# A change to a kernel

A Trainium2 kernel in raw Bass. Each change is traced through the code before it is run; then its result is given, and at the end why.

## The inputs

From the reference program:

~~~python
D_MODEL = 1024
BATCH = 1
SEQ = 128
DEPTH = 2
DEC_BATCH = 1
DEC_SEQ = 1024
PAST_LEN = 256
GRID_W = 64
HG_HEADS = 4
HG_DK = 64
HG_DV = 64
HG_QK = HG_HEADS * HG_DK
HG_W = HG_HEADS * HG_DV
DA_HEADS = 4
DA_DQK = 64
DA_DV = 2 * DA_DQK
DA_QK = 2 * DA_HEADS * DA_DQK
DA_W = DA_HEADS * DA_DV
HY_W = D_MODEL - HG_W - DA_W
HY_ORDER = 2
HY_SHORT = 3
HY_POS_EMB = 33
HY_HIDDEN = 64
HY_SHORT_DECAY_PCT = 0.3
HY_LONG_DECAY_PCT = 1.5
HY_TARGET = 1e-2
N_EXPERTS = 16
EC_CAPACITY_FACTOR = 2
D_FF_EXPERT = 1024
N_MOD = 6
CHUNK = 32
Q_BLOCK = 128
ROPE_BASE = 10000.0
NORM_EPS = 1e-6
IN_SIZES = (HG_QK, HG_QK, HG_QK, HG_W, HG_W, DA_QK, DA_QK, DA_W, (HY_ORDER + 1) * HY_W)
D_IN = 3 * HG_QK + 2 * HG_W + 2 * DA_QK + DA_W + (HY_ORDER + 1) * HY_W
kernel_name = 'hybrid_diffusion_step'
F32 = jnp.float32
~~~

The reference program's inputs, by name, type and shape:

~~~text
x_prompt: float32 [1, 128, 1024]
x_sample: float32 [1, 1024, 1024]
c: float32 [1, 1024]
cache_diff_k: float32 [1, 2, 4, 2, 256, 64]
cache_diff_v: float32 [1, 2, 4, 256, 128]
state_hgrn: float32 [1, 2, 2, 4, 64, 64]
c_ctx: float32 [1024]
norm_g: float32 [2, 2, 1024]
final_norm_g: float32 [1024]
w_mod: float32 [2, 1024, 6144]
b_mod: float32 [2, 6144]
w_in: float32 [2, 1024, 3584]
w_out: float32 [2, 1024, 1024]
hgrn_lb_logits: float32 [2, 2, 256]
hgrn_norm_g: float32 [2, 64]
diff_lambda: float32 [2, 4, 64]
diff_subln_g: float32 [2, 128]
hy_conv_w: float32 [2, 3, 768]
hy_conv_b: float32 [2, 768]
hy_filt_w1: float32 [2, 33, 64]
hy_filt_b1: float32 [2, 64]
hy_filt_w2: float32 [2, 64, 64]
hy_filt_b2: float32 [2, 64]
hy_filt_w3: float32 [2, 64, 1024]
hy_filt_freq: float32 [2, 2, 64]
hy_skip: float32 [2, 2, 256]
w_router: float32 [2, 1024, 16]
w_gate: float32 [2, 16, 1024, 1024]
w_up: float32 [2, 16, 1024, 1024]
w_down: float32 [2, 16, 1024, 1024]
~~~

## The kernel

This version passes the check below. Parts that the changes do not touch are left out, as marked.

~~~python
import math
from contextlib import ExitStack, contextmanager
import numpy as np
import concourse.bass as bass
from concourse import mybir
F32 = mybir.dt.float32
U32 = mybir.dt.uint32
I32 = mybir.dt.int32
ALU = mybir.AluOpType
ACT = mybir.ActivationFunctionType
AX = mybir.AxisListType
P = 128
# ... lines 13 to 15 left out
TOK = LAT + CTX
NT = TOK // P
# ... lines 18 to 23 left out
DQ = 64
# ... lines 25 to 28 left out
E = 16
# ... lines 30 to 34 left out
LEVELS = [64, 32, 16, 8, 4, 2, 1]
# ... lines 36 to 51 left out
        if i + 1 == len(numbers) or numbers[i + 1] != n + 1:
            nc.sync.sem_clear(range(numbers[first], n + 1))
            first = i + 1
@contextmanager
def stage(nc, m, *names):
    with ExitStack() as ctx:
        sems = {n: ctx.enter_context(nc.semaphore(f"{n}_{m.turn % 2}")) for n in names if n[:3] != "sw_"}
        sems.update({n: m.sw_sems[n] for n in names if n[:3] == "sw_"})
        soft = [n for n in names if n[:3] == "sw_"]
        clear(nc, m.used)
        m.held.close()
        with nc.Block(no_gpsimd_drain=not soft) as block:
            yield block, sems
        if soft:
            nc.gpsimd.dma_reset()
            nc.all_engine_barrier()
        m.used = [s.num for s in sems.values()]
        m.turn += 1
        m.held = ctx.pop_all()
W_ORDER = [1, 2, 0, 3, 11, 12, 13, 9, 10, 4, 5, 6, 7, 8]
TOK_BLOCKS = (3, 4, 9, 10)
def projection_pieces():
    out = []
    for slot, b in enumerate(W_ORDER):
        if b in TOK_BLOCKS:
            out += [(slot, b, 0, t) for t in range(NT)]
        else:
            out += [(slot, b, jj, q) for jj in range(2) for q in range(TOK // TC)]
    return out
PIECES = projection_pieces()
def end_of(b, jj=1):
    return max(p for p, x in enumerate(PIECES) if x[1] == b and x[2] <= jj) + 1
def w_in_block(m, l, slot):
    return m.d["w_in"][l].rearrange("(k p) (b n) -> b p k n", p=P, n=256)[W_ORDER[slot]]
def project_and_recur(nc, m, l):
    lb = m.lb
    NL = len(LEVELS) + 2
    HG_NAMES = ("loaded", "dve_small", "act_small", "softplus_x", "logsig", "keys_made", "diff", "softplus_d", "act_step",
                "gate_step", "scanned", "state_loaded", "rest", "from_a", "from_rest", "queries", "keys", "transposed",
                "keys_taken", "decay", "update", "chained", "s_stored", "s_cleared", "mask_loaded", "att_cleared",
                "span", "cleared", "weight", "operand", "plain", "scores", "placed", "out_done", "out_taken", "g_loaded",
                "step", "root", "out_ready", "hg_turned", "hg_kept")
    PR_NAMES = ("w_loaded0", "w_loaded1", "done", "taken", "hy_stored0", "hy_stored1", "av_stored0", "av_stored1",
                "av_stored2", "av_stored3")
    AT_NAMES = ("tables_loaded", "keys_loaded", "values_loaded", "lambda_loaded", "shuffled", "turned", "kept",
                "k_turned", "k_taken", "kv_stored", "lam_step", "lam_exp", "roped")
    T1 = [m.qe[:, i] for i in range(4)]
    T2 = [m.ke_t.rearrange("p c i n -> p (c i n)")[:, i * TOK:(i + 1) * TOK] for i in range(4)]
    T3 = [m.A.rearrange("p i c n -> p (i c n)")[:, i * TOK:(i + 1) * TOK] for i in range(4)]
    f = [m.fk[:, i] for i in range(4)]
    steps = [[(0, n), (1, LT - 1 - n)] for n in range(LT - 1)] + [[(0, LT), (1, LT)]]
    seq = []
    for ct in range(2):
        seq += [(ct, d, lev) for d in range(2) for lev in range(len(LEVELS))]
        seq += [(ct, 1, lev) for lev in range(len(LEVELS), NL)]
    ops = [sum(lev < len(LEVELS) for _, _, lev in seq[:n + 1]) for n in range(len(seq))]
    NS = len(seq)
    FIRST_HY = end_of(3)
    AT_LEVELS = FIRST_HY + 10
    with_piece = [n for n in range(NS) if n % 4 != 3 or n in (15, 31)]
    assert len(with_piece) == end_of(10) - AT_LEVELS
    def A(i, off):
        return m.A[:, i, :, off:off + P]
    def end(i):
        return m.A[:, i, :, P:P + 1].to_broadcast([P, NT, P])
    def tiles(x):
        return x.rearrange("p (c t) -> p c t", t=P)
# ... lines 119 to 126 stand in the diff
    with stage(nc, m, *HG_NAMES, *PR_NAMES, *AT_NAMES) as (block, s):
        @block.sync
        def _(sp):
            sp.dma_start(lb[:, 0:8], m.d["lb_logits"]).then_inc(s["loaded"], 16)
            sp.dma_start(m.lay[:, :], m.d["layer_const"][l].partition_broadcast(P)).then_inc(s["loaded"], 16)
            sp.dma_start(m.lamv[:, :], m.d["diff_lambda"][l].partition_broadcast(P)).then_inc(s["lambda_loaded"], 16)
            sp.dma_start(m.mask[:, :, :, :], m.d["hg_mask"]).then_inc(s["mask_loaded"], 16)
            sp.dma_start(m.hg_gain[:, :], m.d["hgrn_norm_g"][l].partition_broadcast(P)).then_inc(s["g_loaded"], 16)
            sp.wait_ge(s["s_cleared"], 1)
            for d in range(2):
                for ct in range(2):
                    for hh in range(2):
                        r, cols = slice(hh * DQ, (hh + 1) * DQ), slice(hh * DQ, (hh + 1) * DQ)
                        sp.dma_start(m.S[d][r, ct, 0 if d == 0 else LT - 1, cols], m.d["state"][l, d, ct, r, :])\
                            .then_inc(s["state_loaded"], 16)
            def load_w(slot):
                if slot < len(W_ORDER):
                    sp.wait_ge(s["done"], end_of(W_ORDER[slot - 2]))
                    sp.dma_start(m.Wr[:, slot % 2], w_in_block(m, l, slot)).then_inc(s[f"w_loaded{slot % 2}"], 16)
            for slot, b in enumerate(W_ORDER):
                if b >= 11:
                    for jj in range(2):
                        i = (b - 11) * 2 + jj
                        sp.wait_ge(s["taken"], end_of(b, jj))
                        sp.dma_start(m.zhy_dram[i * P:(i + 1) * P, :], m.zstage[:, i % 2])\
                            .then_inc(s[f"hy_stored{i % 2}"], 16)
                if b in (9, 10):
                    for t in range(NT):
                        n = (b - 9) * NT + t
                        sp.wait_ge(s["taken"], end_of(b) - NT + t + 1)
                        sp.dma_start(m.av_dram[t * P:(t + 1) * P, (b - 9) * 256:(b - 8) * 256], m.tstage[:, n % 4])\
                            .then_inc(s[f"av_stored{n % 4}"], 16)
                if b == 10:
                    sp.wait_ge(s["chained"], 8 * len(steps))
                    for d in range(2):
                        for ct in range(2):
                            for hh in range(2):
                                r = slice(hh * DQ, (hh + 1) * DQ)
                                sp.dma_start(m.o["s"][l, d, 2 * ct + hh], m.S[d][r, ct, LT, r])\
                                    .then_inc(s["s_stored"], 16)
                load_w(slot + 2)
                if b == 4:
                    sp.wait_ge(s["out_taken"], 6)
                    sp.dma_start(m.cos[:, :], m.d["rope_cos"]).then_inc(s["tables_loaded"], 16)
                    sp.dma_start(m.sin[:, :], m.d["rope_sin"]).then_inc(s["tables_loaded"], 16)
                    for j in range(2):
                        for h in range(HEADS):
                            sp.dma_start(m.kraw[:, j, h, :].rearrange("p (m d) -> p m d", d=DQ),
                                         m.d["cache_k"][l, h, :, j * P:(j + 1) * P, :].rearrange("m t d -> t m d"))\
                                .then_inc(s["keys_loaded"], 16)
                    for j in range(2):
                        sp.dma_start(m.vctx[:, j], m.d["cache_v"][l, :, j * P:(j + 1) * P, :].rearrange("h t v -> t h v"))\
                            .then_inc(s["values_loaded"], 16)
                    for n in range(4):
                        sp.wait_ge(s[f"av_stored{n}"], 16 * ((2 * NT - n + 3) // 4))
                    sp.dma_start(m.av[:, :, :], m.av_dram.rearrange("(t p) v -> p t v", p=P))\
                        .then_inc(s["values_loaded"], 16)
                    sp.wait_ge(s["values_loaded"], 48)
                    sp.dma_start(m.o["v"][l].rearrange("h t v -> t h v"),
                                 m.av[:, LT, :].rearrange("p (h v) -> p h v", v=DV)).then_inc(s["kv_stored"], 16)
            for i in range(2):
                sp.wait_ge(s[f"hy_stored{i}"], 48)
            sp.wait_ge(s["s_stored"], 128)
            sp.wait_ge(s["k_taken"], 3)
            for h in range(HEADS):
                sp.dma_start(m.o["k"][l, h].rearrange("m t d -> t m d"),
                             m.kout[:, h].rearrange("p (m d) -> p m d", d=DQ)).then_inc(s["kv_stored"], 16)
            sp.wait_ge(s["kv_stored"], 16 * (HEADS + 1))
        @block.gpsimd
        def _(pool):
# ... lines 197 to 203 stand in the diff
            for ct in range(2):
                nc.gpsimd.memset(m.att[:, ct], 0.0).then_inc(s["att_cleared"], 1)
            pool.wait_ge(s["tables_loaded"], 32)
            for i in range(8):
                pool.wait_ge(s["shuffled"], i + 1)
                x = m.aqk[:, i, 0:LAT]
                nc.gpsimd.tensor_tensor(x, x, m.cos[:, :], ALU.mult).then_inc(s["kept"], 1)
        @block.tensor
        def _(pe):
            order = iter(range(len(PIECES)))
            def piece():
                p = next(order)
                slot, b, jj, q = PIECES[p]
                if slot >= 2:
                    pe.wait_ge(s[f"w_loaded{slot % 2}"], 16 * (slot // 2))
                if p >= 2:
                    pe.wait_ge(s["taken"], p - 1)
                at = (6 + p % 2) * 512
                for k in range(KD):
                    if b in TOK_BLOCKS:
                        last = nc.tensor.matmul(m.ps[:, at:at + 256], m.hT[:, k, q * P:(q + 1) * P],
                                                m.Wr[:, slot % 2, k, :], start=(k == 0), stop=(k == KD - 1))
                    else:
                        last = nc.tensor.matmul(m.ps[:, at:at + TC], m.Wr[:, slot % 2, k, jj * P:(jj + 1) * P],
                                                m.hT[:, k, q * TC:(q + 1) * TC], start=(k == 0), stop=(k == KD - 1))
                last.then_inc(s["done"], 1)
            def turn_keys(i):
                pe.wait_ge(s["keys"], i + 1)
                if i >= 2:
                    pe.wait_ge(s["keys_taken"], i - 1)
                src = (m.E if i < 2 else m.X)[:, i % 2]
                for ch in range(NT):
                    at = (i % 2) * 1536 + ch * P
                    last = nc.tensor.transpose(m.ps[:, at:at + P], src[:, ch * P:(ch + 1) * P], m.ident[:, :])
                last.then_inc(s["transposed"], 1)
            def state_updates():
                pe.wait_ge(s["keys_taken"], 4)
                for n, pair in enumerate(steps):
                    for d, ch in pair:
                        for ct in range(2):
                            i = 2 * d + ct
                            at = (n * 4 + i) * DQ
                            for hh in range(2):
                                h = 2 * ct + hh
                                last = nc.tensor.matmul(m.ps[hh * DQ:(hh + 1) * DQ, at:at + DQ],
                                                        m.ke_t[:, ch, i, hh * DQ:(hh + 1) * DQ],
                                                        m.hi[:, ch, h * DQ:(h + 1) * DQ], start=True, stop=True)
                    last.then_inc(s["update"], 1)
            def level_scores(n):
                ct, d, lev = seq[n]
                if n == 0:
                    pe.wait_ge(s["chained"], 8 * len(steps))
                if n >= 2:
                    pe.wait_ge(s["placed"], n - 1)
                if n == NL + len(LEVELS):
                    pe.wait_ge(s["out_taken"], 3)
                if lev < len(LEVELS):
                    pe.wait_ge(s["operand"], ops[n])
                else:
# ... lines 263 to 273 stand in the diff
                for ch in range(NT):
                    at = ch * P
                    if ch < LT:
                        for dd in range(2):
                            nc.tensor.matmul(m.ps[:, at:at + P], m.qe[:, 2 * dd + ct, ch * P:(ch + 1) * P],
                                             m.S[dd][:, ct, ch, :], start=(dd == 0), stop=False)
                    for hh in range(2):
                        h = 2 * ct + hh
                        last = nc.tensor.matmul(m.ps[:, at + hh * DQ:at + (hh + 1) * DQ], m.att[:, ct, hh, ch, :],
                                                m.hi[:, ch, h * DQ:(h + 1) * DQ], start=(ch == LT),
                                                stop=(hh == 1 or ch == LT))
                    if ch % 4 == 3 or ch == NT - 1:
                        last.then_inc(s["out_done"], 1)
            for _ in range(FIRST_HY + 2):
                piece()
            for i in range(4):
                turn_keys(i)
                piece()
            piece()
            state_updates()
            for _ in range(3):
                piece()
            for n in range(NS):
                level_scores(n)
                if n in with_piece:
                    piece()
                if n in (NS // 2 - 1, NS - 1):
                    recurrent_out(n // (NS // 2))
            for _ in range(end_of(6) - end_of(10)):
                piece()
            pe.wait_ge(s["keys_loaded"], 16 * 8)
            pe.wait_ge(s["out_taken"], 6)
            for j in range(2):
                for h in range(HEADS):
                    last = nc.tensor.transpose(m.ps[:, j * 512 + h * P:j * 512 + (h + 1) * P], m.kraw[:, j, h, :],
                                               m.ident[:, :])
                last.then_inc(s["k_turned"], 1)
            for _ in range(len(PIECES) - end_of(6)):
                piece()
            pe.wait_ge(s["out_ready"], 1)
            for ct in range(2):
                if ct == 1:
                    pe.wait_ge(s["k_taken"], 2)
                for t in range(NT):
                    at = (1 - ct) * 1536 + t * P
                    last = nc.tensor.transpose(m.ps[:, at:at + P], m.o_sb[:, t, ct * P:(ct + 1) * P], m.ident[:, :])
                last.then_inc(s["hg_turned"], 1)
            pe.wait_ge(s["taken"], len(PIECES))
            for h in range(HEADS):
                last = nc.tensor.transpose(m.ps[:, 3072 + h * P:3072 + (h + 1) * P], m.aqk[:, 4 + h, LAT:TOK],
# ... lines 324 to 326 left out
        def _(act):
            c = Count(s["act_step"])
            order = iter(range(len(PIECES)))
            def evict():
# ... lines 331 to 333 left out
                at, cols = (6 + p % 2) * 512, slice(q * TC, (q + 1) * TC)
                func, scale = ACT.Copy, 1.0
                if b in (1, 2):
                    out = m.fk[:, (b - 1) * 2 + jj, cols]
                elif b == 0:
                    out = m.hq[:, jj, cols]
# ... lines 340 to 353 left out
                else:
                    if b == 5 and jj == 0 and q == 0:
                        act.wait_ge(s["s_stored"], 128)
                    out, scale = m.aqk[:, (b - 5) * 2 + jj, cols], DQ ** -0.5 if b < 7 else 1.0
# ... lines 358 to 395 left out
                    evict()
            for _ in range(5):
                evict()
            def take(i):
                act.wait_ge(s["transposed"], i + 1)
                nc.scalar.activation(m.ke_t[:, :, i, :],
                                     m.ps[:, (i % 2) * 1536:(i % 2) * 1536 + TOK].rearrange("p (c n) -> p c n", n=P),
                                     ACT.Copy).then_inc(s["keys_taken"], 1)
            for i in range(4):
                if i == 2:
                    evict()
                    evict()
                if i >= 2:
                    take(i - 2)
                    evict()
                    act.wait_ge(s["queries"], i - 1)
                act.wait_ge(s["scanned"], i + 1)
                nc.scalar.activation(tiles(m.X[:, i % 2, 0:TOK]), A(i, 1 if i < 2 else 0), ACT.Exp)\
                    .then_inc(s["from_a"], 1)
                if i < 2:
                    evict()
                act.wait_ge(s["rest"], i + 1)
                nc.scalar.activation(m.E[:, i % 2, 0:TOK], m.E[:, i % 2, 0:TOK], ACT.Exp)\
                    .then_inc(s["from_rest"], 1)
                if i < 2:
                    evict()
            nc.scalar.activation(m.dec[:, :, :], m.A[:, :, :, P], ACT.Exp).then_inc(s["decay"], 1)
            take(2)
            evict()
            take(3)
            def weight(n):
                if n >= NS:
                    return
                ct, d, lev = seq[n]
                if lev < len(LEVELS):
                    act.wait_ge(s["span"], ops[n])
                    nc.scalar.activation(m.E[:, n % 2, 0:TOK], m.E[:, n % 2, 0:TOK], ACT.Exp)\
# ... lines 433 to 445 stand in the diff
                    act.wait_ge(s["out_done"], 3 * ct + g + 1)
                    at = c0 * P
                    nc.scalar.activation(m.o_sb[:, c0:c0 + nch, ct * P:(ct + 1) * P],
                                         m.ps[:, at:at + nch * P].rearrange("p (c n) -> p c n", n=P), ACT.Copy)\
                        .then_inc(s["out_taken"], 1)
            weight(0)
            weight(1)
            for _ in range(AT_LEVELS - FIRST_HY - 5):
                evict()
            for n in range(NS):
                weight(n + 2)
                if n in with_piece:
                    evict()
                if n in (NS // 2 - 1, NS - 1):
                    take_out(n // (NS // 2))
            for _ in range(NT):
                evict()
            act.wait_ge(s["step"], 3)
            nc.scalar.activation(m.small[:, 0:n_rows], m.small[:, 0:n_rows], ACT.Sqrt).then_inc(s["root"], 1)
            for _ in range(end_of(6) - end_of(4)):
                evict()
            for j in range(2):
                act.wait_ge(s["k_turned"], j + 1)
                nc.scalar.activation(m.kctx[:, :, j * P:(j + 1) * P],
                                     m.ps[:, j * 512:(j + 1) * 512].rearrange("p (h n) -> p h n", n=P), ACT.Copy)\
                    .then_inc(s["k_taken"], 1)
            for _ in range(len(PIECES) - end_of(6)):
                evict()
            for ct in range(2):
                act.wait_ge(s["hg_turned"], ct + 1)
                at = (1 - ct) * 1536
                nc.scalar.activation(m.oT[:, ct], m.ps[:, at:at + TOK], ACT.Copy)
            act.wait_ge(s["k_turned"], 3)
            nc.scalar.activation(m.kout[:, :, :], m.ps[:, 3072:3584].rearrange("p (h n) -> p h n", n=P), ACT.Copy)\
                .then_inc(s["k_taken"], 1)
        @block.vector
        def _(dve):
# ... lines 483 to 522 left out
            for i in range(4):
                dve.wait_ge(s["gate_step"], 4 + i + 1)
                for ch in range(NT):
                    last = nc.vector.tensor_tensor_scan(m.A[:, i, ch, 1:], m.ones[:, :], m.A[:, i, ch, 1:], 0.0,
                                                        ALU.mult, ALU.add)
                last.then_inc(s["scanned"], 1)
            for i in range(4):
                if i >= 2:
                    dve.wait_ge(s["transposed"], i - 1)
                    dve.wait_ge(s["queries"], i - 1)
# ... lines 533 to 535 left out
                wq, wk = (m.X, m.E) if i < 2 else (m.E, m.X)
                dve.wait_ge(s["from_a"], i + 1)
                dve.wait_ge(s["from_rest"], i + 1)
                nc.vector.tensor_tensor(m.qe[:, i], m.hq[:, i % 2], wq[:, i % 2, 0:TOK], ALU.mult)\
                    .then_inc(s["queries"], 1)
                nc.vector.tensor_tensor(wk[:, i % 2, 0:TOK], f[i], wk[:, i % 2, 0:TOK], ALU.mult)\
                    .then_inc(s["keys"], 1)
            def span(n):
                if n >= NS:
                    return
                ct, d, lev = seq[n]
                if lev >= len(LEVELS):
                    return
                i, h, b = 2 * d + ct, LEVELS[lev], n % 2
                if n >= 2:
                    dve.wait_ge(s["operand"], ops[n - 2])
                a = m.A[:, i]
                nb = P // (2 * h)
                lo, hi = halves(m.E[:, b, 0:TOK], h)
                mid = a[:, :, 0:P].rearrange("p c (b w) -> p c b w", w=2 * h)[:, :, :, h:h + 1]\
                    .to_broadcast([P, NT, nb, h])
                shift = 1 if d == 0 else 0
                w = a[:, :, shift:shift + P].rearrange("p c (b two j) -> p c b two j", two=2, j=h)
                left, right = w[:, :, :, 0, :], w[:, :, :, 1, :]
                nc.vector.tensor_tensor(lo, mid, left, ALU.subtract)
                nc.vector.tensor_tensor(hi, right, mid, ALU.subtract).then_inc(s["span"], 1)
            def operands(n):
                if n >= NS:
                    return
                ct, d, lev = seq[n]
                if lev >= len(LEVELS):
                    return
                i, h, b = 2 * d + ct, LEVELS[lev], n % 2
                if n >= 2:
                    dve.wait_ge(s["scores"], n - 1)
                lo, hi = halves(m.E[:, b, 0:TOK], h)
                dve.wait_ge(s["weight"], ops[n])
                xlo, xhi = halves(m.X[:, b, 0:TOK], h)
                qlo, qhi = halves(m.hq[:, ct], h)
# ... lines 575 to 584 stand in the diff
                if (d, lev) == (0, 0):
                    dve.wait_ge(s["att_cleared"], ct + 1)
# ... lines 587 to 594 stand in the diff
                msk = msk.unsqueeze(1).unsqueeze(1).to_broadcast([P, 2, NT, 64 // h, h])
                nc.vector.copy_predicated(out, msk, dat).then_inc(s["placed"], 1)
            dve.wait_ge(s["queries"], 4)
            span(0)
            span(1)
            dve.wait_ge(s["state_loaded"], 128)
            dve.wait_ge(s["decay"], 1)
            dve.wait_ge(s["update"], len(steps))
            for n, pair in enumerate(steps):
                for d, ch in pair:
                    for ct in range(2):
                        i = 2 * d + ct
                        if n and ch != LT:
                            dve.wait_ge(s["chained"], 8 * (n - 1) + 2 * i + 2)
                        for hh in range(2):
                            r = slice(hh * DQ, (hh + 1) * DQ)
                            u = m.ps[r, (n * 4 + i) * DQ:(n * 4 + i + 1) * DQ]
                            if ch == LT:
                                nc.vector.tensor_copy(m.S[d][r, ct, ch, r], u).then_inc(s["chained"], 1)
                            else:
                                nxt = ch + 1 if d == 0 else ch - 1
                                nc.vector.scalar_tensor_tensor(m.S[d][r, ct, nxt, r], m.S[d][r, ct, ch, r],
                                                               m.dec[r, i, ch:ch + 1], u, ALU.mult, ALU.add)\
                                    .then_inc(s["chained"], 1)
            dve.wait_ge(s["mask_loaded"], 16)
            dve.wait_ge(s["cleared"], 1)
            operands(0)
            for n in range(NS):
                span(n + 2)
                operands(n + 1)
                place(n)
            c = Count(s["step"])
            dve.wait_ge(s["out_taken"], 6)
            c.then_wait(dve, nc.vector.tensor_tensor(m.hsq[:, :, :], m.o_sb[:, :, :], m.o_sb[:, :, :], ALU.mult))
            c.then_wait(dve, nc.vector.tensor_reduce(sm, m.hsq.rearrange("p c (h v) -> p c h v", v=DQ), AX.X, ALU.add))
            c.then_wait(dve, nc.vector.tensor_scalar(m.small[:, 0:n_rows], m.small[:, 0:n_rows], 1.0 / DQ, EPS, ALU.mult,
                                                     ALU.add))
            dve.wait_ge(s["root"], 1)
            c.then_wait(dve, nc.vector.reciprocal(m.small[:, 0:n_rows], m.small[:, 0:n_rows]))
            c.then_wait(dve, nc.vector.tensor_tensor(o4, o4, sm.unsqueeze(3).to_broadcast([P, NT, HEADS, DQ]),
                                                     ALU.mult))
            dve.wait_ge(s["g_loaded"], 16)
            c.then_wait(dve, nc.vector.tensor_tensor(o4, o4, m.hg_gain[:, :].unsqueeze(1).unsqueeze(1)
                                                     .to_broadcast([P, NT, HEADS, DQ]), ALU.mult))
# ... lines 639 to 652 left out
def conv_weights(m, j, both=False):
# ... lines 654 to 658 left out
def attention(nc, m, l):
# ... lines 660 to 678 left out
    with stage(nc, m, "spectra_loaded", "z_loaded0", "z_loaded1", "z_loaded2", "centred", "tapped", "scores0", "scores1", "scores2", "step", "peak", "probs0", "probs1", "probs2", "ratio", "combined",
# ... lines 680 to 691 left out
        def _(pe):
            def score(n, g):
                if n >= (n_late if g else NJ):
                    return
                qt, h = jobs[n]
                if n:
                    pe.wait_ge(s[f"probs{g}"], 2 * n)
                keys = group_keys(qt, h, g)
                for mp in range(2):
                    r = slice(mp * DQ, (mp + 1) * DQ)
                    last = nc.tensor.matmul(banks[g][:, mp, 0:keys.shape[1]], m.aqk[r, h, qt * P:(qt + 1) * P],
                                            keys[r], start=True, stop=True)
                last.then_inc(s[f"scores{g}"], 1)
# ... lines 705 to 736 left out
            for g in range(3):
                score(0, g)
            for n in range(NJ + 1):
                score(n + 1, 0)
                score(n + 1, 1)
                turn(n - 1, 1)
                score(n + 1, 2)
# ... lines 744 to 748 left out
        def _(dve):
            c = Count(s["ratio"])
            st = Count(s["step"])
            def maxima(n):
# ... lines 753 to 759 left out
                for g in range(3):
                    if g:
                        dve.wait_ge(s[f"scores{g}"], n + 1)
# ... lines 763 to 809 left out
        def _(act):
# ... lines 811 to 822 left out
            def take(n, r):
# ... lines 824 to 829 left out
                nc.scalar.activation(m.aT[:, n % 2, js[0]:js[-1] + 1, :].rearrange("p a b -> p (a b)"),
                                     m.ps[:, 3072:3072 + len(js) * P], ACT.Copy).then_inc(s["taken"], 1)
# ... lines 832 to 865 left out
    return sum(engine in TAKERS[PAIRS[i][0]] for i in range(q + 1))
def modulate_filter_norm(nc, m, l):
# ... lines 868 to 875 left out
    with stage(nc, m, *(f"w_loaded{b}" for b in range(NBUF)), "w_used", "rows_kept", "turned", "mod_kept", "mod_shaped", "step",
# ... lines 877 to 938 left out
        def _(pe):
# ... lines 940 to 959 left out
            def hidden(layer):
                for c0, c1 in ((0, 512), (512, HT)):
                    for half in range(2):
                        r = slice(half * HID, (half + 1) * HID)
# ... lines 964 to 969 left out
            def taps(p):
                for dd in range(2):
# ... lines 972 to 974 left out
                    if len(TAP_PAIRS[p]) == 1:
                        for half, c0 in ((0, HT - HID), (1, 0)):
                            r = slice(half * HID, (half + 1) * HID)
                            last = nc.tensor.matmul(m.ps[r, dd * 1024:dd * 1024 + 512], m.hy_h[r, c0:c0 + HID], w[r],
                                                    start=True, stop=True)
                    else:
                        for half, t in enumerate(TAP_PAIRS[p]):
                            r, c0 = slice(half * HID, (half + 1) * HID), t * P - half * HT
# ... lines 983 to 1058 left out
        def _(act):
            def keep(b):
# ... lines 1061 to 1065 left out
                nc.scalar.activation(m.mod_rows[:, b % 2, :], m.ps[:, 3072:3584], ACT.Copy)\
# ... lines 1067 to 1112 left out
            for q, (kind, part, ft) in enumerate(PAIRS):
                base = (q % 2) * 1024
                if kind == "late":
# ... lines 1116 to 1118 left out
                    nc.scalar.activation(m.parts[part][ft][0], m.ps[:, base:base + 1024].rearrange("p (h x) -> p h x", h=2),
                                         ACT.Copy).then_inc(s["taken_act"], 1)
                elif kind == "early":
                    act.wait_ge(s["spectrum"], q + 1)
                    nc.scalar.activation(m.parts[part][ft][1][:, 1], m.ps[:, base + 512:base + 1024], ACT.Copy)\
                        .then_inc(s["taken_act"], 1)
                elif kind == "ctx":
                    act.wait_ge(s["spectrum"], q + 1)
                    nc.scalar.activation(m.f_ctx.rearrange("p n c -> p (n c)"), m.ps[:, base:base + 1024], ACT.Copy)\
# ... lines 1128 to 1138 left out
        def _(dve):
# ... lines 1140 to 1171 left out
            for p, pair in enumerate(TAP_PAIRS):
                a0, step, n = pair[0], pair[-1] - pair[0] or 1, len(pair)
                for dd in range(2):
                    dve.wait_ge(s["taps_done"], 2 * p + dd + 1)
                    tiles = slice(a0, pair[-1] + 1, step)
# ... lines 1177 to 1245 left out
            def take_rows(q):
# ... lines 1247 to 1249 left out
                for i in range(2):
                    at = slice(32 * i, 32 * i + 2)
# ... lines 1252 to 1288 left out
def mix_and_norm(nc, m, l):
# ... lines 1290 to 1300 left out
    with stage(nc, m, *(f"unit{p}" for p in range(4)), *(f"inv{p}" for p in range(4)), *(f"z{j}" for j in range(3, 6)),
# ... lines 1302 to 1511 left out
        def _(act):
# ... lines 1513 to 1518 left out
            def take_in(ct):
                act.wait_ge(s["turned_in"], ct + 1)
                at = 4 * ct * 512
                nc.scalar.activation(m.hu[:, 0:LT, ct * P:(ct + 1) * P],
                                     m.ps[:, at:at + LAT].rearrange("p (t n) -> p t n", n=P), ACT.Copy)\
                    .then_inc(s["hu_ready"], 1)
                nc.scalar.activation(m.hu[:, LT, ct * P:(ct + 1) * P], m.ps[:, at + LAT:at + TOK], ACT.Copy)\
                    .then_inc(s["hu_ctx"], 1)
            def take(ct):
                act.wait_ge(s["turned"], ct + 1)
                at = 4 * ct * 512
                nc.scalar.activation(m.hu[:, 0:LT, ct * P:(ct + 1) * P],
                                     m.ps[:, at:at + LAT].rearrange("p (t n) -> p t n", n=P), ACT.Copy)\
                    .then_inc(s["hu_ready"], 1)
            def copy_late(n):
# ... lines 1534 to 1536 left out
                nc.scalar.activation(m.late_copy[:, n % 2], late_phases(n % 2), ACT.Copy).then_inc(s["copied"], 1)
# ... lines 1538 to 1542 left out
            def scale_rows(a, b):
                for i in range(a, b):
                    t, h = ROWS[i]
                    row = m.o_att[:, t, h * DV:(h + 1) * DV]
                    last = nc.scalar.activation(row, row, ACT.Copy, scale=m.small[:, i:i + 1])
# ... lines 1548 to 1568 left out
            nc.scalar.activation(m.hu[:, LT, :], m.ps[:, 7 * 512 + 256:8 * 512], ACT.Copy).then_inc(s["hu_ctx"], 1)
            copy_late(3)
            for g, (h, t0, t1) in enumerate(groups):
                act.wait_ge(s["att_turned"], g + 1)
                at = (g % 2) * 512
                nc.scalar.activation(m.oT[:, 2 + h, t0 * P:t1 * P], m.ps[:, at:at + (t1 - t0) * P], ACT.Copy,
# ... lines 1575 to 1583 left out
            def keep(q):
                act.wait_ge(s["routed"], q + 1)
                nc.scalar.activation(m.by_expert[:, q * TC:(q + 1) * TC], m.ps[:, 3072:3072 + TC], ACT.Copy)\
# ... lines 1587 to 1603 left out
            nc.scalar.activation(m.aff.rearrange("p t e -> p (t e)"), m.ps[:, 3584:3584 + NT * E], ACT.Copy)
# ... lines 1605 to 1607 left out
        def _(dve):
# ... lines 1609 to 1655 left out
            def multiply(order, ct):
                cols = slice(order * HYW + ct * P, order * HYW + (ct + 1) * P)
# ... lines 1658 to 1665 left out
            def merge(order, ct):
                n = 2 * order + ct
                pairs = m.fold_c.rearrange("p (r q two x) -> p r q two x", r=2, q=2, two=2)
# ... lines 1669 to 1689 left out
            def ctx_products(order):
                cols = slice(order * HYW, (order + 1) * HYW)
# ... lines 1692 to 1777 left out
def route_and_experts(nc, m, l):
# ... lines 1779 to 1782 left out
    with stage(nc, m, "centred", "exps", "aff", "turned", "aff_t", "found", "cast", "rev_loaded", "sel_turned", "sel_kept",
# ... lines 1784 to 1933 left out
        def _(act):
# ... lines 1935 to 1937 left out
            nc.scalar.activation(m.aff_t[0:E2, 0:LAT // 2], m.ps[0:E2, 512:1024], ACT.Copy).then_inc(s["aff_t"], 1)
            nc.scalar.activation(m.aff_t[0:E, LAT // 2:LAT // 2 + P], m.ps[0:E, 1024:1024 + P], ACT.Copy)\
                .then_inc(s["aff_t"], 1)
            act.wait_ge(s["sel_turned"], 1)
            nc.scalar.activation(m.sel.rearrange("p n e -> p (n e)"), m.ps[:, 2048:2048 + 2 * E2], ACT.Copy)\
                .then_inc(s["sel_kept"], 1)
            for e in range(E):
# ... lines 1945 to 1954 left out
                for n in range(8):
                    act.wait_ge(s["down_done"], e * 8 + n + 1)
                    at = (4 + n % 2) * 512
                    for a, b, g in ((0, CAP_L, 0), (CAP_L, CAP, 1)):
                        last = nc.scalar.activation(m.yT[:, n, a:b], m.ps[:, at + a:at + b], ACT.Copy,
# ... lines 1960 to 1962 left out
            nc.scalar.activation(m.p_y[:, 1], m.ps[:, D:2 * D], ACT.Copy).then_inc(s["p_rows"], 1)
        @block.vector
        def _(dve):
# ... lines 1966 to 1976 left out
            for cols, out in ((slice(0, half), m.affp[:, 0:half, 0:E]), (slice(half, LT), m.affp[:, 0:half, 32:E2]),
                              (slice(LT, NT), m.affp[:, half:half + 1, 0:E])):
# ... lines 1979 to 2055 left out
def epilogue(nc, m):
    with stage(nc, m, *(f"x_loaded{t}" for t in range(NT)), "g_loaded", "squared", "mean", "root", "inverse", "gained",
# ... lines 2058 to 2061 left out
        def _(sp):
            for t in range(NT):
                sp.dma_start(m.er_x[:, t], m.x_dram[t * P:(t + 1) * P, :]).then_inc(s[f"x_loaded{t}"], 16)
            sp.dma_start(gain, m.d["final_norm_g"].partition_broadcast(P)).then_inc(s["g_loaded"], 16)
# ... lines 2066 to 2080 left out
        def _(dve):
            for a in range(NT // G):
                r = slice(a * G, (a + 1) * G)
# ... lines 2084 to 2089 left out
                if a == 0:
                    dve.wait_ge(s["g_loaded"], 16)
# ... lines 2092 to 2100 left out
def build(nc, d, outs):
# ... lines 2102 to 2104 left out
    m.used, m.held, m.turn = [], ExitStack(), 0
    with ExitStack() as ctx:
        def sb(name, shape, dt=F32):
            return ctx.enter_context(nc.sbuf_tensor(name, shape, dt))
        m.ps = ctx.enter_context(nc.psum_tensor("ps", [P, 8 * 512], F32))
        m.ident = sb("ident", [P, P])
        m.ones = sb("ones", [P, P])
        m.cond = sb("cond", [P, KD, 2])
        m.select = sb("select_sb", [P, 2])
        m.mod = sb("mod", [P, NMOD * KD, 2])
        rows = sb("row_stats", [P, 4, NT])
        m.ss, m.ms, m.rt, m.rs = (rows[:, i] for i in range(4))
        m.small = sb("small", [P, NT * HEADS])
        m.dec = sb("dec", [P, 4, NT])
        m.lb = sb("lb", [P, 36])
        m.lam = sb("lam", [P, 4])
        m.lay = sb("lay", [P, 4])
        m.hg_gain = sb("hg_gain", [P, DQ])
        arena = sb("arena", [P, ARENA])
        def view(at, *dims):
            n = int(np.prod(dims))
            assert at + n <= ARENA, (at, dims)
            a = arena[:, at:at + n]
            names = "abcd"[:len(dims)]
            if len(dims) == 1:
                return a
            return a.rearrange(f"p ({' '.join(names)}) -> p {' '.join(names)}", **dict(zip(names, dims)))
        m.view = view
        m.R_OT, m.R_ZC, m.R_ZT, m.R_W, m.R_FREE = 0, 9216, 25344, 34560, 42752
        m.hT = m.oT = view(m.R_OT, KD, TOK)
        m.Wr = view(9216, 2, KD, 256)
        m.fk, m.hq = view(13312, 4, TOK), view(17920, 2, TOK)
        m.hi = m.o_sb = view(20224, NT, 256)
        m.xbuf = view(9216, NT, D)
        m.xbuf0, m.sq0 = view(24832, NT, D), view(24832 + NT * D, D)
        m.A = view(22528, 4, NT, P + 1)
        m.qe = view(27172, 4, TOK)
# ... lines 2142 to 2148 stand in the diff
        m.zstage = view(49060, 2, TOK)
        m.tstage = view(51364, 4, 256)
        m.lamv = view(51364, 4 * DQ)
        m.hsq, m.gate = view(22528, NT, 256), view(24832, NT, 256)
        m.aqk = view(31780, 2 * HEADS, TOK)
        m.av = view(43300, NT, HEADS * DV)
        m.cos, m.sin = view(13312, LAT), view(14336, LAT)
        m.rot = view(15360, 2, LAT)
        m.kout = view(17408, HEADS, P)
        m.kraw = view(18176, 2, HEADS, P)
        m.kctx = view(40996, HEADS, PAST)
        m.vctx = view(42020, 2, HEADS, DV)
        m.prob = view(17408, 2, 2, LAT + PAST)
        m.aT = view(22528, 2, (LAT + PAST) // P, P)
        m.nmax, m.rsum, m.total = view(43044, 40, 2), view(43124, 40, 2), view(43204, 40, 2)
        m.sums, m.mix, m.part = view(52004, 40, 2, 3), view(52244, 40), view(52284, 2, 2, 3)
        m.o_att = view(9216, NT, 512)
        m.z = [view(at, TOK) for at in (13824, 14976, 16128, 6912, 8064, 6912)]
        m.iunit = [view(at, 2, 2, LAT // 4) for at in (13824, 14848, 15872, 18944)]
        m.hv = [view(at + TOK * n, TOK) for at, js in ((29184, 2), (19968, 4)) for n in range(js)]
        m.ctab = view(24576, 4, CTX)
        m.c_y = view(35584, 2, HYW)
        m.h_r, m.h_i = view(25088, LT, 512), view(47908, LT, 512)
        m.late_copy = view(16896, 2, LAT)
        m.hys = arena[:, 31488:35584].rearrange("p (t r n f c) -> p t r n f c", t=2, r=2, n=4, f=2)
        m.hu = view(36352, NT, HYW)
        m.funit = [view(38656 + 1024 * p, 2, 2, LAT // 4) for p in range(4)]
        m.fold_b, m.fold_c = view(42752, 2 * LAT), view(44800, 2 * LAT)
        m.c_f = view(46848, 2, 512)
        m.select_e = sb("select_e_sb", [P, E])
        m.row_number = sb("row_number_sb", [P, 1])
        m.sub_gain = sb("sub_gain", [P, 1])
        conv = sb("layer_weights", [P, 84 + LAYER_SMALL - 28])
        m.layer_small = conv[:, 84 - 28:]
        m.hy_cw, m.hy_cb, m.hy_skip = conv[:, 56:74], conv[:, 74:80], conv[:, 80:84]
        m.b_mod, m.norm_g = conv[:, 84:84 + NMOD * KD], conv[:, 84 + NMOD * KD:]
        m.hy_sum, m.hy_rn, m.hy_cb2, m.hy_skip2 = (conv[:, 8 * i:8 * i + 8].rearrange("p (g n) -> p g n", g=2)
# ... lines 2186 to 2274 left out
def host_arrays(i):
# ... lines 2276 to 2290 left out
    a["state"] = i["state_hgrn"][0].reshape(2, 2, 2, P, DQ)
    a["hgrn_norm_g"] = i["hgrn_norm_g"]
    mask = np.zeros((P, 2, len(LEVELS) + 2, 64), np.uint32)
    key = np.arange(P)[:, None]
    col = np.arange(64)
    for n, h in enumerate(LEVELS):
# ... lines 2297 to 2299 left out
    for par in range(2):
        mask[:, :, len(LEVELS) + par] = (key == 2 * col + par)[:, None]
    a["hg_mask"] = mask
    pos = np.arange(LAT)
    sub = np.arange(P) % DQ
# ... lines 2305 to 2311 left out
    a["diff_lambda"] = i["diff_lambda"].reshape(DEPTH, 4 * DQ)
# ... lines 2313 to 2315 left out
    for half in range(2):
        r = slice(half * HID, (half + 1) * HID)
# ... lines 2318 to 2358 left out
OUTS = {"x": (TOK, D), "k": (DEPTH, HEADS, 2, CTX, DQ), "v": (DEPTH, HEADS, CTX, DV),
        "s": (DEPTH, 2, HEADS, DQ, DQ)}
# ... lines 2361 to 2372 left out
~~~

## The check

Each version is built for the chip and then run in the instruction-level simulator with its race detector on. The run must end, and the outputs must be finite and agree with the reference within bounds. A version can fail by a data race, a semaphore race, a deadlock, NaN or inf, wrong values, a read of memory that it has not written, or a refusal by the build. The simulator fills memory that was never written with NaN and refuses most reads of bytes that still belong to an earlier tile. The race detector takes semaphore waits and drains, with what follows from them, as order. Queue order serves between TensorE's matmuls and transposes, except in the row-tile case below; on another engine it does not order a compute instruction's write after an earlier compute instruction's read, whatever the distance. It also counts as data races, when nothing orders them, two engines on one PSUM bank and 32-partition quadrant, reads included; two matmuls from different row tiles of one tiling mode into one bank and quadrant; and two Pool instructions in which different Q7 cores both read or both write the same 16 partitions, the cores being counted from each operand's start partition. A wait on an engine's compute instruction covers its earlier compute instructions. Most reads of SBUF or PSUM bytes last written under another tensor's name are refused, padding included.

## Change 1, to the kernel above

~~~diff
--- before.py
+++ after.py
@@ -119,8 +119,8 @@
     def halves(x, h):
         v = x.rearrange("p (c b two j) -> p c b two j", c=NT, two=2, j=h)
         return v[:, :, :, 0, :], v[:, :, :, 1, :]
-    def queries(b, hh, h):
-        return m.xq[hh * DQ:(hh + 1) * DQ, b, :, hh].rearrange("p c (b j) -> p c b j", j=h)
+    def queries(b, h):
+        return m.xq[:, b].rearrange("p c (b j) -> p c b j", j=h)
     n_rows = NT * HEADS
     o4 = m.o_sb.rearrange("p c (h v) -> p c h v", v=DQ)
     sm = m.small[:, 0:n_rows].rearrange("p (c h) -> p c h", h=HEADS)
@@ -197,7 +197,6 @@
             for d in range(2):
                 last = nc.gpsimd.memset(m.S[d][:, :, :, :], 0.0)
             last.then_inc(s["s_cleared"], 1)
-            nc.gpsimd.memset(m.xq[:, :, :, :, :], 0.0)
             pool.wait_ge(s["transposed"], 4)
             nc.gpsimd.memset(m.X[:, :, :], 0.0).then_inc(s["cleared"], 1)
             pool.wait_ge(s["update"], len(steps))
@@ -263,11 +262,11 @@
                     pe.wait_ge(s["plain"], n + 1 - ops[n])
                 operands = [m.X[:, n % 2]] if lev < len(LEVELS) else [m.fk[:, ct], m.fk[:, 2 + ct]]
                 for ch in range(NT):
-                    at = (n % 2) * 1536 + ch * P
                     for keys in operands:
-                        last = nc.tensor.matmul(m.ps[:, at:at + P], keys[:, ch * P:(ch + 1) * P],
-                                                m.xq[:, n % 2, ch].rearrange("p hh t -> p (hh t)"),
-                                                start=keys is operands[0], stop=keys is operands[-1])
+                        for hh in range(2):
+                            r, at = slice(hh * DQ, (hh + 1) * DQ), hh * 1536 + (n % 2) * 960 + ch * 64
+                            last = nc.tensor.matmul(m.ps[:, at:at + 64], keys[r, ch * P:(ch + 1) * P], m.xq[r, n % 2, ch],
+                                                    start=keys is operands[0], stop=keys is operands[-1])
                 last.then_inc(s["scores"], 1)
             def recurrent_out(ct):
                 pe.wait_ge(s["placed"], (ct + 1) * (NS // 2))
@@ -433,13 +432,10 @@
                         .then_inc(s["weight"], 1)
                 else:
                     act.wait_ge(s["scores"], n - 1)
-                    for hh in range(2):
-                        r = slice(hh * DQ, (hh + 1) * DQ)
-                        last = nc.scalar.activation(
-                            m.xq[r, n % 2, :, hh],
-                            m.hq[r, ct].rearrange("p (c j two) -> p c j two", c=NT, two=2)[:, :, :, lev - len(LEVELS)],
-                            ACT.Copy)
-                    last.then_inc(s["plain"], 1)
+                    nc.scalar.activation(
+                        m.xq[:, n % 2],
+                        m.hq[:, ct].rearrange("p (c j two) -> p c j two", c=NT, two=2)[:, :, :, lev - len(LEVELS)],
+                        ACT.Copy).then_inc(s["plain"], 1)
             def take_out(ct):
                 for g, c0 in enumerate(range(0, NT, 4)):
                     nch = min(4, NT - c0)
@@ -575,10 +571,7 @@
                 klo, khi = halves(f[i], h)
                 keys, wk, k0, wq, q0 = (xlo, lo, klo, hi, qhi) if d == 0 else (xhi, hi, khi, lo, qlo)
                 nc.vector.tensor_tensor(keys, wk, k0, ALU.mult)
-                for hh in range(2):
-                    r = slice(hh * DQ, (hh + 1) * DQ)
-                    last = nc.vector.tensor_tensor(queries(b, hh, h), wq[r], q0[r], ALU.mult)
-                last.then_inc(s["operand"], 1)
+                nc.vector.tensor_tensor(queries(b, h), wq, q0, ALU.mult).then_inc(s["operand"], 1)
             def place(n):
                 ct, d, lev = seq[n]
                 dve.wait_ge(s["scores"], n + 1)
@@ -587,8 +580,9 @@
                 else:
                     dve.wait_ge(s["placed"], n)
                 h = LEVELS[lev] if lev < len(LEVELS) else 1
-                dat = m.ps[:, (n % 2) * 1536:(n % 2) * 1536 + TOK]\
-                    .rearrange("p (c hh b j) -> p hh c b j", c=NT, hh=2, j=h)
+                at = (n % 2) * 960
+                dat = m.ps[:, 0:3072].rearrange("p (hh x) -> p hh x", hh=2)[:, :, at:at + NT * 64]\
+                    .rearrange("p hh (c b j) -> p hh c b j", c=NT, j=h)
                 msk = m.mask[:, d, lev].rearrange("p (b j) -> p b j", j=h)
                 half = (1 if d == 0 else 0) if lev < len(LEVELS) else lev - len(LEVELS)
                 out = m.att[:, ct].rearrange("p hh c (b two j) -> p hh c b two j", two=2, j=h)[:, :, :, :, half, :]
@@ -2142,7 +2136,7 @@
         m.S = [view(31780, 2, NT, P), view(34084, 2, NT, P)]
         m.X = view(36388, 2, TOK)
         m.E = view(38692, 2, TOK)
-        m.xq = view(40996, 2, NT, 2, 64)
+        m.xq = view(40996, 2, NT, 64)
         m.ke_t = view(43300, NT, 4, P)
         m.att = view(43300, 2, 2, NT, P)
         m.mask = view(47908, 2, 9, 64).bitcast(U32)
~~~

### Trace

1. The hunks in order.
- `queries`: loses `hh`; it views all 128 partitions of `m.xq[:, b]`.
- Pool: the memset of `m.xq` is removed.
- `level_scores`: one K=128 matmul of 128 columns per chunk becomes two K=64 matmuls of 64 columns, on partitions `r`, at PSUM column `hh * 1536 + (n % 2) * 960 + ch * 64`.
- `weight`: two half-partition copies into `m.xq` become one, which increments `plain`.
- `operands`: two half-partition products become one, which increments `operand`.
- `place`: the PSUM read `dat` follows the new columns.
- `m.xq` shrinks from (2, NT, 2, 64) to (2, NT, 64) at 40996.

2. Constants. `TOK = LAT + CTX` is 1024 + 128 = 1152, so NT = 9 and LT = 8. NL = 9 and NS = 2 × (14 + 2) = 32, which agrees with `n in (15, 31)`. A bank holds 512 fp32 columns of `m.ps`.

3. The removed memset. It carried no increment and no wait. Is any byte of `m.xq` read unwritten? Slot b has 9 × 64 = 576 columns on 128 partitions. `queries(b, h)` has shape [128, 9, 64/h, h], equal to `wq` and `q0` from `halves`, and covers the whole slot. For n = 14, 15, 30, 31 the activation writes [128, 9, 64], again the whole slot. The matmul waits on `operand` ≥ `ops[n]` or `plain` ≥ `n + 1 - ops[n]`, and each is still incremented once per step, so the counts stand. The zero blocks are no longer needed. Overwrites of a slot are held by `dve.wait_ge(s["scores"], n - 1)` and `act.wait_ge(s["scores"], n - 1)`. The new extent 40996..42147 lies inside the old one. On Pool, the next instruction after the `m.S` memsets is now the wait on `transposed` ≥ 4, and `m.X` is disjoint from `m.S`.

4. Operand legality. For hh = 1, `keys[r, ...]` and `m.xq[r, ...]` both start at partition 64, with K = 64, M = 128, N = 64, and the output starts at partition 0. The Trainium skill, TensorE: Matmul & The Clock Gate, ties the row tile to the operands' start partition, among 0/32/64/96. So hh = 0 is row tile 0 and hh = 1 is row tile 64. Both write all four PSUM quadrants. The merged VectorE product has both SBUF inputs starting at partition 0.

5. Columns and banks.
- Even n, hh = 0: 0..575, with ch 0-7 in bank 0 and ch 8 in bank 1 (512..575).
- Odd n, hh = 0: 960..1535, with ch 0 in bank 1 (960..1023) and ch 1-8 in bank 2.
- Even n, hh = 1: 1536..2111, with ch 0-7 in bank 3 and ch 8 in bank 4 (2048..2111).
- Odd n, hh = 1: 2496..3071, with ch 0 in bank 4 (2496..2559) and ch 1-8 in bank 5.

Every start is a multiple of 64, so no output crosses a bank edge. Before the change, even n used banks 0-2 and odd n banks 3-5. Now banks 1 and 4 are shared by both parities.

6. Do two row tiles meet in one bank? Among the scores, row tile 0 stays in banks 0-2 and row tile 64 in banks 3-5. `piece` writes banks 6 and 7. `recurrent_out` writes columns 0..1151 with full-K matmuls, which is a different tiling, after its wait on `placed`; the row-tile clause is therefore not triggered.

7. Accumulation at the plain levels (n = 14, even). For ch = 0 the order is: hh 0 start in bank 0, hh 1 start in bank 3, hh 0 stop, hh 1 stop. The Trainium skill, PSUM — Partial Sum Buffer, states that a first matmul clears the written-bits of its own bank only. The two open groups sit in different banks, and each chunk's group finishes before the next start in that bank. The sums are right.

8. `place` indexing. `dat[p, hh, c, b, j]` is column hh × 1536 + at + c × 64 + b × h + j, which matches step 5. The largest inner offset is 960 + 575 = 1535, inside the 1536 half. The shape [128, 2, 9, 64/h, h] equals that of `msk` and `out`. `place(n)` reads banks 0, 1, 3, 4 for even n and 1, 2, 4, 5 for odd n.

9. Is `place(n)` on VectorE ordered against `level_scores(n + 1)` on TensorE, now that both touch banks 1 and 4?
- `place(0)` waits `scores` ≥ 1 and `att_cleared` ≥ 1, then reads columns 512..575 of bank 1 on all partitions.
- `level_scores(1)` has no `placed` wait, since n < 2. It waits `operand` ≥ `ops[1]` = 2. VectorE issues `operands(0)`, then `span(2)`, `operands(1)`, `place(0)`. The increment to 2 comes from `operands(1)`, which is issued before `place(0)`, so it says nothing about that read.
- Between the two score steps TensorE runs `piece()` (0 is in `with_piece`), which waits on `taken`. The ScalarE waits before that eviction are on `span` ≥ `ops[2]`, from `span(2)`, also issued before `place(0)`. No chain passes through `placed`.
- In the other direction, `place(0)` does not wait for `scores` ≥ 2.

So the matmul ch = 0, hh = 0 of step 1 writes 960..1023 in bank 1 with nothing ordering it against the read of 512..575 in bank 1. The same holds for 2496..2559 against 2048..2111 in bank 4. The bytes differ, yet the check counts two engines on one bank and quadrant as a data race, and the PSUM page cited in step 7 warns that different addresses in one bank × quadrant still collide.

10. Middle and last trips. `level_scores(6)` waits `placed` ≥ 5, which covers `place(0..4)`. `place(5)` reads 960..1023 while step 6, ch 8, writes 512..575: bank 1 again, unordered. At n = 31 the wait is `placed` ≥ 30, leaving `place(30)` open against step 31. Only n = 16 is safe, because `recurrent_out(0)` waits `placed` ≥ 16 first.

11. Remaining places. `level_scores(16)` waits `out_taken` ≥ 3, covering all three reads of columns 0..1151 by `take_out(0)`. `level_scores(0)` waits `chained` ≥ 8 × 8 = 64, after the reads of the state updates in columns 0..2047. `m.kctx` and `m.vctx` reuse the arena after `out_taken` ≥ 6, as their printed waits show. No wait value changed, so no new cycle forms.

12. Weighing. Shapes, values, initialisation and semaphore counts close in steps 3, 4, 7, 8 and 11. The one fault is the shared banks 1 and 4: the wait `placed` ≥ n − 1 leaves `place(n - 1)` unordered with `level_scores(n)`, on every schedule, first at n = 1. The forecast is that the build succeeds and the race detector reports a PSUM bank conflict between VectorE's `copy_predicated` and TensorE's score matmul.

Verdict before the run: it fails with a data race (chance of passing: 4 in 100).

### Result

The version failed with a data race.

~~~text
PsumBankConflict: PSUM bank conflict (core 0): DVE READ(ps) and the earlier PE WRITE(ps) both use PSUM bank 1, partitions 0-31, and nothing orders them: the earlier instruction is PE instruction #719 and engine DVE is only synchronized with PE instructions through #710.
Prior Instruction I-1681 :  PE Matmult wait:S[operand_0]>=2 out=[dt.float32@ps_set+960:[[4096, 128], [1, 64]]] in=[dt.float32@arena_set+41572:[[52400, 64], [1, 64]], dt.float32@arena_set+37540:[[52400, 64], [1, 128]]] start_tensor_calc=True stop_tensor_calc=True tile_size=(64, 128) tile_position=(0, 0) 
Current Instruction I-3682 : DVE CopyPredicated wait:S[att_cleared_0]>=1 out=[dt.float32@arena_set+43364:[[52400, 128], [128, 18], [1, 64]]] in=[dt.uint32@arena_set+47908:[[52400, 128], [0, 2], [0, 9], [1, 64]], dt.float32@ps_set:[[4096, 128], [1536, 2], [1, 576]]]  update:S[placed_0]++1
~~~

## Trying a fix

Step 9 found it. The earlier PE write at `ps+960` is step 1's ch 0, hh 0 matmul, after `operand` >= 2; the DVE read of 576 columns is `place(0)`. They share bank 1. With these columns, `level_scores(n)` must wait for `place(n - 1)`: four 576-column regions cannot have separate banks within banks 0-5.

~~~diff
--- before.py
+++ after.py
@@ -253,6 +253,6 @@
                 if n == 0:
                     pe.wait_ge(s["chained"], 8 * len(steps))
-                if n >= 2:
-                    pe.wait_ge(s["placed"], n - 1)
+                if n >= 1:
+                    pe.wait_ge(s["placed"], n)
                 if n == NL + len(LEVELS):
                     pe.wait_ge(s["out_taken"], 3)
~~~

Every score step from n = 1 now starts after the preceding `place`, and `place(n)` already waits for `scores` >= n + 1, so banks 1 and 4 never have two users. The new risk is a cycle. `place(n - 1)` needs `scores` >= n, and `operands(n)` before it needs `weight` and `scores` >= n - 1, all from earlier score steps and pieces, so none closes. A fault hidden behind the first, in left-out lines, is the remaining doubt. Chance of passing: 91 in 100.

The patched version passed the check.

The run confirms that ordering each score step behind the preceding `place` clears the check, and that no second fault was hidden. The patched version was not run on a chip.

The patch cures the fault but adds more order than needed. "`level_scores(n)` must wait for `place(n - 1)`" is too wide: only ch 8 of an even step and ch 0 of an odd one enter a shared bank. It gives up overlap of the other chunks with that `place`.

## Why change 1 failed

The wait `placed` ≥ n − 1 also stands in the original kernel. It sufficed there because even steps kept to banks 0-2 and odd steps to banks 3-5.

The deciding rule is in the Trainium skill, PSUM — Partial Sum Buffer: two engines on one bank × quadrant collide even at disjoint columns. By that page a chip is harmed whenever the accesses overlap in time (`PSUM_COLLISION`, mostly wrong reads).

The trace in hindsight. Steps 5 and 9 decided it; step 9 named the reported pair and bank. One detail of step 9 is false: "The ScalarE waits before that eviction are on `span` ≥ `ops[2]`". Piece p = `AT_LEVELS` waits `taken` ≥ p − 1, met by the eviction of piece p − 2, one of the five issued after `weight(1)` and before `weight(2)`; the last `span` wait before it is `ops[1]` = 2. The conclusion is unaffected. "No chain passes through `placed`" rested partly on left-out lines of `evict`, unflagged; the message confirms that the pair is unordered.

The printed message names one pair, in bank 1; the bank 4 conflict and the trips of step 10 are not in it. The patched version orders them too. It also still omits the `m.xq` memset and keeps the row tiles in the banks of step 6, which supports steps 3 and 6 for the check.

To carry over. When a change repacks double-buffered PSUM columns, map each parity's columns to 512-column banks and check that any bank and 32-partition quadrant that two engines reach in different parities, or that two row tiles of one tiling mode write, has a wait or an explicit drain, with what follows from them, ordering the two accesses; a wait that lags one step protects only parities that share no bank and quadrant.
